# A change to a kernel

A Trainium2 kernel in raw Bass. Each change is traced through the code before it is run; then its result is given, and at the end why.

## The inputs

From the reference program:

~~~python
D_MODEL = 1024
BATCH = 1
SEQ = 512
DEPTH = 2
CHUNK = 64
HEAD_DIM = 64
CONV_WIDTH = 4
ROPE_THETA = 10000.0
EPS = 1e-6
N_BRANCH = 4
LRU_WIDTH = D_MODEL
LRU_BLOCKS = D_MODEL // HEAD_DIM
LRU_BLOCK = LRU_WIDTH // LRU_BLOCKS
LRU_C = 8.0
SSD_WIDTH = D_MODEL
SSD_HEAD_DIM = 64
SSD_HEADS = SSD_WIDTH // SSD_HEAD_DIM
SSD_GROUPS = 2
SSD_STATE = 128
SSD_CONV_CH = SSD_WIDTH + 2 * SSD_GROUPS * SSD_STATE
SWA_HEADS = D_MODEL // HEAD_DIM
SWA_KV_HEADS = 4
SWA_WIDTH = SWA_HEADS * HEAD_DIM
SWA_KV_WIDTH = SWA_KV_HEADS * HEAD_DIM
WINDOW = 128
WINDOW_CHUNKS = WINDOW // CHUNK
DIFF_HEADS = D_MODEL // (2 * HEAD_DIM)
DIFF_WIDTH = DIFF_HEADS * 2 * HEAD_DIM
Q_BLOCK = 128
IN_SIZES = (LRU_WIDTH, LRU_WIDTH,
            SSD_WIDTH, SSD_CONV_CH, SSD_HEADS,
            SWA_WIDTH, SWA_KV_WIDTH, SWA_KV_WIDTH, SWA_WIDTH,
            DIFF_WIDTH, DIFF_WIDTH, DIFF_WIDTH, DIFF_WIDTH,
            N_BRANCH * D_MODEL)
D_IN = sum(IN_SIZES)
~~~

The reference program's inputs, by name, type and shape:

~~~text
x: float32 [1, 512, 1024]
pre_norm_g: float32 [2, 1024]
w_in: float32 [2, 1024, 15376]
b_merge: float32 [2, 4096]
lru_conv_w: float32 [2, 4, 1024]
lru_conv_b: float32 [2, 1024]
lru_w_r: float32 [2, 16, 64, 64]
lru_b_r: float32 [2, 1024]
lru_w_i: float32 [2, 16, 64, 64]
lru_b_i: float32 [2, 1024]
lru_lambda: float32 [2, 1024]
ssd_conv_w: float32 [2, 4, 1536]
ssd_conv_b: float32 [2, 1536]
ssd_dt_bias: float32 [2, 16]
ssd_a_log: float32 [2, 16]
ssd_d: float32 [2, 16]
ssd_norm_g: float32 [2, 1024]
swa_sinks: float32 [2, 16]
diff_lq1: float32 [2, 64]
diff_lk1: float32 [2, 64]
diff_lq2: float32 [2, 64]
diff_lk2: float32 [2, 64]
diff_norm_g: float32 [2, 128]
w_branch: float32 [2, 4, 1024, 1024]
w_out: float32 [2, 1024, 1024]
post_norm_g: float32 [2, 1024]
~~~

## The kernel

This version passes the check below. Parts that the changes do not touch are left out, as marked.

~~~python
import math
from contextlib import ExitStack
import numpy as np
import concourse.bass as bass
from concourse import mybir
F32 = mybir.dt.float32
F16 = mybir.dt.float16
BF16 = mybir.dt.bfloat16
ACT = mybir.ActivationFunctionType
ALU = mybir.AluOpType
AX = mybir.AxisListType.X
P = 128
D = 1024
S = 512
L = 2
KT = D // P
ST = S // P
HD = 64
PW = 256
EPS = 1e-6
WS = 64.0
IWS = 1.0 / WS
NS = 2
NB = 2
NEG = -1e30
C_XA, C_GA, C_Z, C_XBC = 0, D, 2 * D, 3 * D
C_DT = C_XBC + D + 512
C_QC = C_DT + 16
C_KC, C_VC, C_GC = C_QC + D, C_QC + D + 256, C_QC + D + 512
C_QD = C_GC + D
C_KD, C_VD, C_GD, C_MG = C_QD + D, C_QD + 2 * D, C_QD + 3 * D, C_QD + 4 * D
PANELS = []
# ... lines 33 to 39 left out
def _merge(n):
    out = []
    for c in range(4):
        out += [("mg", 4 * n + c, "in", C_MG + n * D + PW * c), ("br", 4 * n + c, "br", PW * c)]
    return out
# ... lines 45 to 53 left out
NP = len(PANELS)
SLOT = {(k, i): p for p, (k, i, _, _) in enumerate(PANELS)}
VECTOR_FREES = {"ga", "z", "gc", "gd", "br"}
ROPES = ["kc"] + ["qc"] * 4 + ["qd", "kd"] * 4
SSD_SLOT = [16, 17, 18, 19, 21, 22, 23, 24]
SSD_END = {20: 0, 25: 1}
SWA0 = SLOT[("qc", 0)] + 2
DIFF0 = SLOT[("qd", 0)] + 4
DIFF_END = {DIFF0 + 4 * h + 4: h for h in range(4)}
CONV_SLOTS = [p for p in range(NP) if PANELS[p][0] in ("xa", "conv")]
def product_steps(p):
    if DIFF0 <= p < DIFF0 + 16 or SWA0 <= p < SWA0 + 8:
        return 10, 13
    if p in SSD_SLOT:
        return 8, 12
    if p in SSD_END:
        return 8, 14
    if p == SLOT[("conv", 10)]:
        return 8, 15
    return 8, 12
def freed_by_vector(tile):
    return PANELS[tile // 2][0] in VECTOR_FREES
def act_frees(tile):
    return sum(not freed_by_vector(t) for t in range(tile + 1))
def dve_frees(tile):
    return sum(freed_by_vector(t) for t in range(tile + 1))
def transposed_before(p):
    return sum(2 for q in range(p - 1) if PANELS[q][0] == "conv" and PANELS[q][1] != 10)
def gate_writes(tile):
    return sum(PANELS[t // 2][0] in ("ga", "z", "gc", "gd", "mg") for t in range(tile))
def gate_uses(tile):
    return sum(PANELS[t // 2][0] in ("ga", "z", "gc", "gd") for t in range(tile + 1))
def conv_tiles(p):
    return 2 * sum(q < p for q in CONV_SLOTS)
K_ID, K_TRI, K_ONES, K_COS, K_SIN = 0, 128, 256, 384, 896
K_KEPT = 1408
K_STRICT, K_ML, K_MR, K_N = 1408, 1536, 1664, 1920
A_G, A_BM, A_CW, A_CB, A_BR, A_BI, A_LAM, A_N = 0, 8, 40, 72, 80, 88, 96, 104
B_CW, B_CB, B_NG, B_DG, B_N = 0, 48, 60, 68, 69
R_DTB, R_AL, R_D, R_SINK, R_LQ, R_LI, R_N = 0, 16, 32, 48, 64, 320, 322
def program(nc, x, w_in, w_branch, w_out, w_r, w_i, cols_a, cols_b, rows, post_g, consts, out):
    ctx = ExitStack()
    with ctx:
        def sb(name, shape, dt=F32):
            return ctx.enter_context(nc.sbuf_tensor(name, shape, dt))
        xres = sb("xres", [P, ST, D])
        hT = sb("hT", [P, 2, KT, S], F16)
        M = sb("M", [P, 8, S])
        ys = sb("ys", [P, 2, 4096])
        X = sb("X", [P, 11264])
        Y = sb("Y", [P, 8416])
        stage = sb("stage", [P, NS, KT, PW])
        wsp = sb("wsp", [P, NB, 2, KT, PW], F16)
        G = sb("G", [P, 2, S])
        T = sb("T", [P, 1032])
        K = sb("K", [P, K_KEPT])
# ... lines 110 to 116 left out
        PS = ctx.enter_context(nc.psum_tensor("PS", [P, 8, 512], F32))
# ... lines 118 to 121 left out
        def half(b, part):
            return ys[:, b, 2048 * part:2048 * part + 2048].bitcast(F16).rearrange("p (t s) -> p t s", s=S)
        Y_HI = [half(0, 0), half(1, 0)]
        Y_LO = [half(0, 1), half(1, 1)]
# ... lines 126 to 129 left out
        BT = X[:, 0:1024].rearrange("p (g s) -> p g s", g=2)
        CT = X[:, 1024:2048].rearrange("p (g s) -> p g s", g=2)
# ... lines 132 to 136 left out
        sy = X[:, 4096:4608].rearrange("p (e u n) -> p e u n", e=2, u=2)
        def pair(at):
            return [X[:, at + 1024 * b:at + 1024 * b + 1024].rearrange("p (u s) -> p u s", u=2) for b in range(2)]
        qD, kD, gD = pair(0), pair(2048), pair(4096)
        vD = [X[:, 6144 + 1024 * b:7168 + 1024 * b].rearrange("p (c n) -> p c n", c=ST) for b in range(2)]
        rraw, rswap, rcos = (X[:, 8192 + 1024 * b:9216 + 1024 * b].rearrange("p (u s) -> p u s", u=2) for b in range(3))
        kC = Y[:, 0:1024].rearrange("p (u s) -> p u s", u=2)
        kCs = Y[:, 1024:2048].rearrange("p (u s) -> p u s", u=2)
        vC = Y[:, 2048:3072].rearrange("p (c n) -> p c n", c=ST)
        qC = [Y[:, 3072 + 1024 * b:4096 + 1024 * b].rearrange("p (u s) -> p u s", u=2) for b in range(2)]
        gC = [Y[:, 5120 + 1024 * b:6144 + 1024 * b].rearrange("p (u s) -> p u s", u=2) for b in range(2)]
        wbd = Y[:, 3072:5120].rearrange("p (t r n) -> p t r n", t=8, r=2)
        dtw = Y[:, 2048:2176].rearrange("p (k n) -> p k n", k=KT)
# ... lines 150 to 185 left out
        names = ["next_in", "wbd_zero", "wbd_in", "post_in",
# ... lines 187 to 189 left out
                 "dtw_hi", "dtw_lo", "dt_raw", "sp_in", "sp_exp", "dta_ready", "cs_done", "cs_ready", "dec_ready", "lru_par",
                 "conv_done", "lru_gates", "lru_a", "lru_v", "lru_w", "lru_a2", "lru_vv", "lru_ww", "lru_beta", "lru_bw",
                 "lru_y", "y_hi", "y_lo", "conv_tanh", "conv_silu", "xt_done", "xt_read",
                 "rope_dma", "rope_sin", "rope_done", "kswap",
                 "ssd_tri", "ssd_x", "ssd_g", "ssd_exp", "ssd_mt", "ssd_y", "ssd_out", "ssd_st", "ssd_ss", "ssd_norm", "ssd_T",
                 "yb_hi", "yb_lo", "sw_zero", "sw_s", "sw_m", "sw_e", "sw_n", "sw_T", "sw_Ta", "sw_Tv", "sw_o", "sw_y",
                 "lam_e", "df_s", "df_m", "df_e", "df_a", "df_T", "df_Tr", "df_o", "df_or", "df_ss", "df_sq", "df_n", "df_nT", "df_y",
                 "m_acc", "m_hi", "m_lo", "fin_ss", "fin_sum", "fin_y", "x_pool", "x_dve", "dta16_ready"]
        s = {n: ctx.enter_context(nc.semaphore(n)) for n in kept + names}
        load = [s["load0"], s["load1"]]
        def panel_source(p, of_layer):
            kind, i, which, c0 = PANELS[p]
            if which == "in":
                src = w_in[bass.ds(of_layer, 1), :, c0:c0 + PW]
            elif which == "br":
                src = w_branch[bass.ds(of_layer * 4 + i // 4, 1), :, c0:c0 + PW]
            else:
                src = w_out[bass.ds(of_layer, 1), :, c0:c0 + PW]
            return src.rearrange("a (k p) n -> p (a k) n", p=P)
        def load_first(sp, of_layer, landed):
            sp.dma_start(rowsA, cols_a[bass.ds(of_layer, 1)].rearrange("a r p -> (a r) p")).then_inc(landed, 16)
            sp.dma_start(rowsB, cols_b[bass.ds(of_layer, 1)].rearrange("a r p -> (a r) p")).then_inc(landed, 16)
            sp.dma_start(stage[:, 0], panel_source(0, of_layer)).then_inc(landed, 16)
            sp.dma_start(dtw, w_in[bass.ds(of_layer, 1), :, C_DT:C_DT + 16].rearrange("a (k p) n -> p (a k) n", p=P))\
                .then_inc(landed, 16)
            sp.dma_start(rowp[:, :], rows[bass.ds(of_layer, 1)].rearrange("a b n -> (a b) n").to_broadcast([P, R_N]))\
                .then_inc(landed, 16)
            sp.dma_start(stage[:, 1], panel_source(1, of_layer)).then_inc(landed, 16)
        with nc.Block() as block:
            @block.sync
            def _(sp):
                for q in range(ST):
                    sp.dma_start(xres[:, q, :], x[0, q * P:q * P + P, :]).then_inc(s["x_in"], 16)
                sp.dma_start(K[:, :], consts[:, 0:K_KEPT]).then_inc(s["consts_in"], 16)
                sp.dma_start(Y[:, 0:K_N - K_KEPT], consts[:, K_KEPT:K_N]).then_inc(s["consts_in"], 16)
                load_first(sp, 0, s["first_in"])
                sp.wait_ge(s["first_in"], 96)
                sp.wait_ge(s["consts_in"], 32)
                sp.wait_ge(s["x_in"], 64)
            @block.scalar
            def _(act):
                act.wait_ge(s["x_in"], 64)
                for q in range(ST):
                    act.activation(M[:, 2 * q:2 * q + 2, :].rearrange("p a b -> p (a b)"), xres[:, q, :], ACT.Square,
                                   accum_out=nss[:, q:q + 1])
            @block.vector
            def _(dve):
                dve.memset(eps, EPS)
                dve.wait_ge(s["consts_in"], 32)
                dve.tensor_copy(strict16, Y[:, 0:P])
                dve.tensor_copy(masks[:, :], Y[:, P:4 * P])
                dve.tensor_copy(tri16, tri)
# ... lines 242 to 246 left out
        def _(sp):
            def load_panel(p):
                sp.wait_ge(s["lo_done"], p - NS + 1)
                sp.dma_start(stage[:, p % NS], panel_source(p, layer)).then_inc(load[p % NS], 16)
            sp.wait_ge(s["wbd_zero"], 1)
            for r, w in enumerate((w_r, w_i)):
                for o in range(2):
                    sp.dma_start(wbd[HD * o:HD * o + HD, :, r, HD * o:HD * o + HD],
                                 w[bass.ds(layer, 1)].rearrange("a (t o) i j -> o i (a t) j", o=2)[o])\
                        .then_inc(s["wbd_in"], 16)
            for p in range(2, NP):
                load_panel(p)
            sp.wait_ge(s["y_lo"], 32)
            sp.dma_start(pg, post_g[bass.ds(layer, 1)].rearrange("a b n -> (a b) n").to_broadcast([P, D]))\
                .then_inc(s["post_in"], 16)
            sp.wait_ge(s["lo_done"], NP)
            load_first(sp, layer * -1 + 1, s["next_in"])
            sp.wait_ge(s["next_in"], 96)
        @block.tensor
        def _(pe):
            def mm(o, a, b, start, stop):
                return pe.matmul(o, a, b, start=start, stop=stop, skip_group_check=True)
            def wait_bank(tile):
                if tile >= 4:
                    if freed_by_vector(tile - 4):
                        pe.wait_ge(s["dve_free"], dve_frees(tile - 4))
                    else:
                        pe.wait_ge(s["act_free"], act_frees(tile - 4))
# ... lines 275 to 288 left out
            def beside(p, step):
                between_at, middle_at = product_steps(p)
                if step == between_at:
                    between(p)
                if step == middle_at:
                    middle(p)
# ... lines 295 to 325 left out
            def before(p):
# ... lines 327 to 346 left out
                if SWA0 <= p < SWA0 + 8:
                    for e in range(2):
                        n = 2 * (p - SWA0) + e
                        j, i = divmod(n, 4)
                        if n == 0:
                            pe.wait_ge(s["kswap"], 32)
                            pe.wait_ge(s["yb_hi"], 8)
                            pe.wait_ge(s["yb_lo"], 8)
                        if i == 0:
                            pe.wait_ge(s["rope_done"], 2 + j)
                        if n >= 2:
                            pe.wait_ge(s["sw_y"], n - 1)
                        k0 = HD if i else P
                        for r in range(4):
                            at = HD * (r % 2)
                            keys = (kC if j % 2 == r % 2 else kCs)[at:at + HD, j // 2, (i - 1) * P + k0:(i + 1) * P]
                            o = PS[:, 4 + 2 * e + r % 2, PW * (r // 2) + k0:PW * (r // 2) + PW]
                            mm(o, qC[j % 2][at:at + HD, r // 2, i * P:i * P + P], keys, True, False)
                            if i:
                                mm(o[:, 0:HD], maskQ[at:at + HD], maskK[at:at + HD, HD:P], False, True)
                            last = mm(o[:, PW - HD - k0:PW - k0], maskQ[at:at + HD], maskK[at:at + HD, PW - HD:PW], False, True)
                        last.then_inc(s["sw_s"], 1)
                if DIFF0 <= p < DIFF0 + 16:
                    for e in range(2):
                        n = 2 * (p - DIFF0) + e
                        h2, u, i = n // 8, (n // 4) % 2, n % 4
                        if n % 8 == 0:
                            pe.wait_ge(s["rope_done"], 7 + 2 * h2)
                        if n == 0:
                            pe.wait_ge(s["sw_y"], 16)
                        if n >= 2:
                            pe.wait_ge(s["df_or"], n - 1)
                        if n % 8 < 2 and h2 > 1:
                            pe.wait_ge(s["df_y"], 2 * h2 - 2)
                        if n % 8 in (2, 3) and h2 > 0:
                            pe.wait_ge(s["df_y"], 2 * h2)
                        for t in range(2):
                            at = HD * t
                            o = PS[:, 4 + 2 * e + t, 0:(i + 1) * P]
                            mm(o, qD[h2 % 2][at:at + HD, u, i * P:i * P + P], kD[h2 % 2][at:at + HD, u, 0:(i + 1) * P], True, False)
                            last = mm(o[:, i * P + HD:i * P + P], maskQ[at:at + HD], maskK[at:at + HD, P + HD:PW], False, True)
                        last.then_inc(s["df_s"], 1)
            def between(p):
                if p == 0:
                    pe.wait_ge(s["dtw_hi"], 1)
                    pe.wait_ge(s["dtw_lo"], 1)
                    for q in range(ST):
                        for k in range(KT):
                            o = PS[:, 4, 16 * q:16 * q + 16]
                            mm(o, hT[:, 0, k, q * P:q * P + P], dtws[:, 0, k, :], k == 0, False)
                            mm(o, hT[:, 0, k, q * P:q * P + P], dtws[:, 1, k, :], False, False)
                            last = mm(o, hT[:, 1, k, q * P:q * P + P], dtws[:, 0, k, :], False, k == KT - 1)
                    last.then_inc(s["dt_raw"], 1)
                if p == 1:
                    pe.wait_ge(s["dta_ready"], 1)
                    d = dta.rearrange("p c j -> p (c j)")
                    mm(PS[:, 5, 0:64], tri, d, True, True)
                    mm(PS[:, 6, 0:64], ones, d, True, True).then_inc(s["cs_done"], 1)
                if p in SSD_SLOT:
                    q = SSD_SLOT.index(p)
                    g, c = divmod(q, 4)
                    pe.wait_ge(s["ssd_mt"], q + 1)
                    pe.wait_ge(s["ssd_x"], q + 1)
                    for j in range(8):
                        mm(PS[:, 4, HD * j:HD * j + HD], est[:, j, :], xdt[:, j, :], True, True)
                    if c > 0:
                        pe.wait_ge(s["ssd_st"], 3 * g + c)
                        last = mm(PS[:, 6, :], CT[:, g, c * P:c * P + P], state.rearrange("p j n -> p (j n)"), True, True)
                    if c < 3:
                        last = mm(PS[:, 5, :], Bseq[:, c, g * P:g * P + P], xw.rearrange("p j n -> p (j n)"), True, True)
                    last.then_inc(s["ssd_out"], 1)
                if SWA0 <= p < SWA0 + 8:
                    for e in range(2):
                        n = 2 * (p - SWA0) + e
                        pe.wait_ge(s["sw_n"], n + 1)
                        if n == 0:
                            pe.wait_ge(s["sw_zero"], 1)
                        for k in range(4):
                            for b in range(0 if n % 4 else 1, 2):
                                last = pe.transpose(PS[:, 4 + 2 * e + k // 2, PW * (k % 2) + P * b:PW * (k % 2) + P * b + P],
                                                    sE[:, e, k, P * b:P * b + P], ident)
                        last.then_inc(s["sw_T"], 1)
                if DIFF0 <= p < DIFF0 + 16:
                    for e in range(2):
                        n = 2 * (p - DIFF0) + e
                        pe.wait_ge(s["df_a"], n + 1)
                        for b in range(n % 4 + 1):
                            last = pe.transpose(PS[:, 4 + 2 * e, P * b:P * b + P], dA[:, e, P * b:P * b + P], ident)
                        last.then_inc(s["df_T"], 1)
# ... lines 436 to 516 left out
        def _(act):
            chain = [0]
            def link(ins):
                chain[0] += 1
                ins.then_inc(s["act_chain"], 1)
                act.wait_ge(s["act_chain"], chain[0])
            def split_hi(p):
                if p >= NS:
                    act.wait_ge(load[p % NS], 16 * (p // NS))
                if p >= NB:
                    act.wait_ge(s["tile_done"], 2 * (p - NB + 1))
                act.activation(wsp[:, p % NB, 0], stage[:, p % NS], ACT.Copy, scale=WS).then_inc(s["hi_done"], 1)
            def copy(o, i, scale=1.0):
                return act.activation(o, i, ACT.Copy, scale=scale)
            def evacuate(p, u):
# ... lines 532 to 544 left out
                elif kind in ("xa", "conv"):
                    n = conv_tiles(p) + u
                    if n >= 2:
                        act.wait_ge(s["conv_done"], n - 1)
                    copy(xpad[:, u, 3:3 + S], bank, IWS).then_inc(s["act_free"], 1)
                elif kind in ("kc", "qc", "qd", "kd"):
                    n = rope_index(p)
                    if n >= 1:
                        act.wait_ge(s["rope_done"], n)
                    if kind == "qd" and i == 0:
                        act.wait_ge(s["y_lo"], 24)
                    copy(rraw[:, u, :], bank, IWS if kind in ("kc", "kd") else IWS / 8).then_inc(s["act_free"], 1)
                elif kind in ("vc", "vd"):
                    if kind == "vd" and i >= 2:
                        act.wait_ge(s["df_o"], 8 * (i - 1))
                    dst = vC if kind == "vc" else vD[i % 2]
                    copy(dst[:, 2 * u:2 * u + 2, :].rearrange("p c n -> p (c n)"), bank, IWS).then_inc(s["act_free"], 1)
                elif kind == "out":
                    for h in range(2):
                        square = 3072 + PW * (4 * i + 2 * u + h)
                        act.activation(Y[:, square:square + PW], bank[:, PW * h:PW * h + PW], ACT.Square, scale=IWS,
                                       accum_out=part[:, 2 * u + h, i:i + 1])
                    copy(Mseq[:, 2 * u:2 * u + 2, PW * i:PW * i + PW], bank.rearrange("p (h n) -> p h n", h=2), IWS)\
                        .then_inc(s["act_free"], 1)
                if u == 1 and kind in ("kc", "qc", "qd", "kd"):
                    act.wait_ge(s["act_free"], act_frees(2 * p + 1))
                    for a, b in ((0, 32), (32, 0), (64, 96), (96, 64)):
                        act.dma_start(rswap[a:a + 32], rraw[b:b + 32]).then_inc(s["rope_dma"], 16)
            def before(p):
                if p > 0 and PANELS[p - 1][0] == "vc":
                    act.wait_ge(s["rope_done"], 1)
                    for a, b in ((0, HD), (HD, 0)):
                        act.dma_start(kCs[a:a + HD], kC[b:b + HD]).then_inc(s["kswap"], 16)
                if p > 0 and PANELS[p - 1][0] == "ga":
                    j = PANELS[p - 1][1]
                    act.wait_ge(s["lru_par"], 1)
# ... lines 581 to 592 left out
                    for u in range(2):
                        t = 2 * j + u
                        act.wait_ge(s["lru_y"], t + 1)
                        copy(Y_HI[0][:, t, :], hbuf[:, u, :]).then_inc(s["y_hi"], 1)
                if p > 0 and PANELS[p - 1][0] == "conv":
                    for u in range(2):
# ... lines 599 to 634 left out
                        link(act.activation(dE[:, e, 1, 0:nk], PS[:, 5 + 2 * e, 0:nk], ACT.Exp, bias=dm[:, e, 1:2],
                                            accum_out=dsum[:, e, 1:2]))
                        act.activation(dsum[:, e], dsum[:, e], ACT.Copy).then_inc(s["df_e"], 1)
                if p in DIFF_END:
                    act.wait_ge(s["df_ss"], DIFF_END[p] + 1)
                    act.activation(dss, dss, ACT.Sqrt, scale=1.0 / P, bias=eps).then_inc(s["df_sq"], 1)
            def between(p):
                if p == 0:
                    act.wait_ge(s["sp_in"], 1)
                    link(act.activation(ea, rowp[:, R_AL:R_AL + 16], ACT.Exp))
                    act.activation(spw[:, 2, :], spw[:, 1, :], ACT.Exp).then_inc(s["sp_exp"], 1)
                    act.wait_ge(s["lam_e"], 1)
                    act.activation(lsum, lsum, ACT.Exp).then_inc(s["lam_e"], 1)
                if p == 1:
                    act.wait_ge(s["cs_done"], 1)
                    act.wait_ge(s["cs_ready"], 1)
                    act.activation(ecs.rearrange("p c j -> p (c j)"), PS[:, 5, 0:64], ACT.Exp)
                    link(act.activation(cdec.rearrange("p c j -> p (c j)"), PS[:, 6, 0:64], ACT.Exp))
                    act.activation(dend.rearrange("p c j -> p (c j)"), dend.rearrange("p c j -> p (c j)"), ACT.Exp)\
                        .then_inc(s["dec_ready"], 1)
                if SWA0 <= p < SWA0 + 8:
                    for e in range(2):
                        n = 2 * (p - SWA0) + e
                        k0 = 0 if n % 4 else P
                        act.wait_ge(s["sw_T"], n + 1)
                        if n >= 2:
                            act.wait_ge(s["sw_o"], n - 1)
                        copy(sPT[:, e, 2:4, k0:PW], PS[:, 5 + 2 * e, :].rearrange("p (k n) -> p k n", k=2)[:, :, k0:PW])\
                            .then_inc(s["sw_Ta"], 1)
                if DIFF0 <= p < DIFF0 + 16:
                    for e in range(2):
                        n = 2 * (p - DIFF0) + e
                        nk = (n % 4 + 1) * P
                        act.wait_ge(s["df_T"], n + 1)
                        if n >= 2:
                            act.wait_ge(s["df_o"], n - 1)
                        copy(dPT[:, e, 0:nk], PS[:, 4 + 2 * e, 0:nk]).then_inc(s["df_Tr"], 1)
# ... lines 672 to 744 left out
        def _(dve):
            chain = [0]
            def link(ins):
                chain[0] += 1
                ins.then_inc(s["dve_chain"], 1)
                dve.wait_ge(s["dve_chain"], chain[0])
            def stt(o, a, c, b, op0, op1):
                return dve.scalar_tensor_tensor(out=o, in0=a, scalar=c, in1=b, op0=op0, op1=op1)
            def tt(o, a, b, op):
                return dve.tensor_tensor(o, a, b, op)
            def split_lo(p):
                dve.wait_ge(s["hi_done"], p + 1)
                stt(wsp[:, p % NB, 1].rearrange("p k n -> p (k n)"), stage[:, p % NS].rearrange("p k n -> p (k n)"), WS,
                    wsp[:, p % NB, 0].rearrange("p k n -> p (k n)"), ALU.mult, ALU.subtract).then_inc(s["lo_done"], 1)
            def convolve(u, weights, col, step, bias):
                w = [weights[:, col + step * k:col + step * k + 1] for k in range(4)]
                link(dve.tensor_scalar(cbuf[:, u, :], xpad[:, u, 3:3 + S], w[3], bias, ALU.mult, ALU.add))
                for k in (2, 1):
                    link(stt(cbuf[:, u, :], xpad[:, u, k:k + S], w[k], cbuf[:, u, :], ALU.mult, ALU.add))
                stt(cbuf[:, u, :], xpad[:, u, 0:S], w[0], cbuf[:, u, :], ALU.mult, ALU.add).then_inc(s["conv_done"], 1)
                dve.wait_ge(s["conv_done"], conv_count[0] + 1)
                conv_count[0] += 1
            conv_count = [0]
            def evacuate(p, u):
# ... lines 769 to 771 left out
                if kind in ("ga", "z", "gc", "gd"):
# ... lines 773 to 778 left out
                    else:
                        dst, g, b = (gC if kind == "gc" else gD)[i % 2][:, u, :], G[:, u], bank
                    stt(dst, g, 1.0, b, ALU.add, ALU.mult).then_inc(s["dve_free"], 1)
                elif kind in ("xa", "conv"):
                    dve.wait_ge(s["act_free"], act_frees(tile))
# ... lines 784 to 792 left out
                elif kind == "br":
# ... lines 794 to 797 left out
                    else:
                        n = 2 * (i - 4) + u
                        if n >= 2:
                            dve.wait_ge(s["m_acc"], n - 1)
                        dst = T[:, S * u:S * u + S]
                    stt(dst, G[:, u], 1.0, bank, ALU.add, ALU.mult).then_inc(s["dve_free"], 1)
                if u == 1 and kind in ("kc", "qc", "qd", "kd"):
                    dve.wait_ge(s["act_free"], act_frees(2 * p + 1))
                    link(tt(rcos, rraw, cosT.unsqueeze(1).to_broadcast([P, 2, S]), ALU.mult))
            def softplus():
                v, na, e, r, u, q, t, rl, sp_ = (spw[:, i, :] for i in range(9))
                link(dve.tensor_scalar(na, v, -1.0, None, ALU.mult))
                link(tt(na, na, v, ALU.min))
                dve.tensor_scalar(rl, v, 0.0, None, ALU.max).then_inc(s["sp_in"], 1)
                dve.wait_ge(s["sp_in"], 1)
                dve.wait_ge(s["sp_exp"], 1)
                link(dve.tensor_scalar(r, e, 2.0, None, ALU.add))
                link(dve.reciprocal(r, r))
                link(tt(u, e, r, ALU.mult))
                link(tt(q, u, u, ALU.mult))
                link(dve.tensor_scalar(t, q, 1.0 / 13, None, ALU.mult))
                for k in (11, 9, 7, 5, 3):
                    link(stt(t, t, 1.0 / k, q, ALU.add, ALU.mult))
                link(stt(t, t, 1.0, u, ALU.add, ALU.mult))
                link(stt(sp_, t, 2.0, rl, ALU.mult, ALU.add))
                return sp_
            def scores_in(p):
                if SWA0 <= p < SWA0 + 8:
                    for e in range(2):
# ... lines 827 to 830 left out
                        m, d = (v[:, e].rearrange("p (b s) -> p b s", b=2) for v in (sm, sd))
                        dve.wait_ge(s["sw_s"], n + 1)
                        scores = PS[:, 4 + 2 * e:6 + 2 * e, :].rearrange("p b (s n) -> p b s n", s=2)[:, :, :, k0:PW]
                        link(dve.tensor_reduce(m, scores, AX, ALU.max))
# ... lines 835 to 848 left out
            def before(p):
                if p > 0 and PANELS[p - 1][0] == "ga":
                    j = PANELS[p - 1][1]
                    for u in range(2):
                        t = 2 * j + u
                        dve.wait_ge(s["lru_a2"], t + 1)
                        stt(vbuf[:, u, :], rbuf[:, u, :], 1.0, vbuf[:, u, :], ALU.add, ALU.mult).then_inc(s["lru_vv"], 1)
                        dve.wait_ge(s["lru_w"], t + 1)
                        stt(wbuf[:, u, :], wbuf[:, u, :], 1.0, cbuf[:, u, :], ALU.add, ALU.mult).then_inc(s["lru_ww"], 1)
                    for u in range(2):
                        t = 2 * j + u
# ... lines 860 to 864 left out
                if p > 0 and PANELS[p - 1][0] == "conv":
                    i = PANELS[p - 1][1]
                    for u in range(2):
                        n = conv_tiles(p - 1) + u - 8
                        dve.wait_ge(s["conv_tanh"], n + 1)
                        if i >= 8:
                            dst = (BT if i == 8 else CT)[:, u, :]
                            link(stt(dst, rbuf[:, u, :], 1.0, cbuf[:, u, :], ALU.add, ALU.mult))
                            dve.tensor_scalar(dst, dst, 0.5, None, ALU.mult).then_inc(s["conv_silu"], 1)
                        else:
                            if n >= 6:
                                dve.wait_ge(s["xt_done"], n - 3)
                            stt(wbuf[:, u, :], rbuf[:, u, :], 1.0, cbuf[:, u, :], ALU.add, ALU.mult).then_inc(s["conv_silu"], 1)
                if p > 0 and PANELS[p - 1][0] in ("kc", "qc", "qd", "kd"):
                    kind, i = PANELS[p - 1][0:2]
                    n = rope_index(p - 1)
                    dst = {"kc": kC, "qc": qC[i % 2], "qd": qD[i % 2], "kd": kD[i % 2]}[kind]
                    if kind == "qc" and i >= 2:
                        dve.wait_ge(s["sw_s"], 4 * (i - 1))
                    if kind in ("qd", "kd") and i >= 2:
                        dve.wait_ge(s["df_s"], 8 * (i - 1))
                    if kind == "qc" and i == 0:
                        dve.wait_ge(s["ssd_out"], 8)
                    dve.wait_ge(s["rope_sin"], n + 1)
                    tt(dst, rcos, rswap, ALU.add).then_inc(s["rope_done"], 1)
                if p in SSD_SLOT:
                    q = SSD_SLOT.index(p)
                    dve.wait_ge(s["ssd_g"], q + 1)
# ... lines 893 to 1006 left out
            def after(p):
                if PANELS[p][0] == "br" and PANELS[p][1] >= 12:
                    i = PANELS[p][1] - 12
                    for u in range(2):
                        dve.wait_ge(s["m_hi"], 2 * i + u + 1)
                        stt(Y_LO[0][:, 2 * i + u, :], M[:, 2 * i + u, :], 1.0 / P, Y_HI[0][:, 2 * i + u, :], ALU.mult, ALU.subtract)\
                            .then_inc(s["m_lo"], 1)
# ... lines 1014 to 1046 left out
            for q in range(ST):
                stt(Mseq[:, q, :], Mseq[:, q, :], rin[:, q:q + 1], pg, ALU.mult, ALU.mult).then_inc(s["fin_y"], 1)
                if q >= 2:
                    dve.wait_ge(s["fin_y"], q + 1)
                    tt(xres[:, q, :], xres[:, q, :], Mseq[:, q, :], ALU.add).then_inc(s["x_dve"], 1)
        @block.gpsimd
        def _(pool):
            def tt(o, a, b, op):
                return pool.tensor_tensor(o, a, b, op)
            def rope(p):
                n = rope_index(p)
                pool.wait_ge(s["rope_dma"], 64 * (n + 1))
                tt(rswap, rswap, sinT.unsqueeze(1).to_broadcast([P, 2, S]), ALU.mult).then_inc(s["rope_sin"], 1)
            def triangle(q):
                g, c = divmod(q, 4)
                if q == 0:
                    pool.wait_ge(s["dta16_ready"], 1)
                    pool.wait_ge(s["lru_gates"], 8)
                else:
                    pool.wait_ge(s["ssd_g"], q)
                for part16 in range(2):
                    tt(dtri[:, part16], tri16.unsqueeze(1).to_broadcast([P, 8, P]),
                       dta16[:, part16, c, 8 * g:8 * g + 8].unsqueeze(2).to_broadcast([P, 8, P]), ALU.mult)\
                        .then_inc(s["ssd_tri"], 1)
            pool.memset(wbd.rearrange("p t r n -> p (t r n)"), 0.0).then_inc(s["wbd_zero"], 1)
            for p in range(NP):
                if p > 0 and PANELS[p - 1][0] == "ga":
                    j = PANELS[p - 1][1]
                    for u in range(2):
                        t = 2 * j + u
                        pool.wait_ge(s["lru_a"], t + 1)
                        pool.wait_ge(s["lru_v"], t + 1)
                        tt(rbuf[:, u, :], abuf[:, u, :], abuf[:, u, :], ALU.mult).then_inc(s["lru_a2"], 1)
                    pool.wait_ge(s["lru_beta"], j + 1)
                    for u in range(2):
                        t = 2 * j + u
                        pool.wait_ge(s["lru_ww"], t + 1)
                        tt(wbuf[:, u, :], wbuf[:, u, :], vbuf[:, u, :], ALU.mult).then_inc(s["lru_bw"], 1)
                    for u in range(2):
                        t = 2 * j + u
                        pool.wait_ge(s["y_hi"], t + 1)
                        tt(Y_LO[0][:, t, :], hbuf[:, u, :], Y_HI[0][:, t, :], ALU.subtract).then_inc(s["y_lo"], 1)
                if p in SSD_SLOT:
                    q = SSD_SLOT.index(p)
                    g, c = divmod(q, 4)
                    if q > 0:
                        pool.wait_ge(s["ssd_out"], q)
                        pool.wait_ge(s["ssd_y"], q)
                    if c == 0:
                        pool.wait_ge(s["xt_read"], 6 + 4 * g)
                        pool.wait_ge(s["dec_ready"], 1)
                        pool.wait_ge(s["dta_ready"], 1)
                    xv = xs[g][:, c, :].rearrange("p (j n) -> p j n", j=8)
                    def head(v):
                        return v.unsqueeze(2).to_broadcast([P, 8, HD])
                    hs = slice(8 * g, 8 * g + 8)
                    tt(xdt, xv, head(dtv[:, c, hs]), ALU.mult).then_inc(s["pool_chain"], 1)
                    tt(yt, xv, head(rowp[:, R_D + 8 * g:R_D + 8 * g + 8]), ALU.mult)
                    pool.wait_ge(s["pool_chain"], q + 1)
                    tt(xw, xdt, head(dend[:, c, hs]), ALU.mult).then_inc(s["ssd_x"], 1)
                    if q < 7:
                        triangle(q + 1)
                if p + 1 == SSD_SLOT[0]:
                    triangle(0)
                if PANELS[p][0] in ("kc", "qc", "qd", "kd"):
                    rope(p)
                if p == SWA0 - 1:
                    pool.wait_ge(s["ssd_T"], 8)
                    pool.memset(sE[:, :, :, 0:HD], 0.0).then_inc(s["sw_zero"], 1)
                if SWA0 <= p < SWA0 + 8:
                    for e in range(2):
                        n = 2 * (p - SWA0) + e
                        j, i = divmod(n, 4)
                        pool.wait_ge(s["y_hi"], 8 + n + 1)
                        tt(Y_LO[0][:, 2 * j:2 * j + 2, i * P:i * P + P], sy[:, e], Y_HI[0][:, 2 * j:2 * j + 2, i * P:i * P + P],
                           ALU.subtract).then_inc(s["y_lo"], 1)
                if p in DIFF_END:
                    h2 = DIFF_END[p]
                    for u in range(2):
                        pool.wait_ge(s["y_hi"], 24 + 2 * h2 + u + 1)
                        tt(Y_LO[1][:, 2 * h2 + u, :], dy[:, u, :], Y_HI[1][:, 2 * h2 + u, :], ALU.subtract).then_inc(s["y_lo"], 1)
                if PANELS[p][0] == "br" and PANELS[p][1] >= 4:
                    i = PANELS[p][1]
                    for u in range(2):
                        pool.wait_ge(s["dve_free"], dve_frees(2 * p + u))
                        t = 2 * (i % 4) + u
                        tt(M[:, t, :], M[:, t, :], T[:, S * u:S * u + S], ALU.add).then_inc(s["m_acc"], 1)
            for q in range(2):
                pool.wait_ge(s["fin_y"], q + 1)
                tt(xres[:, q, :], xres[:, q, :], Mseq[:, q, :], ALU.add).then_inc(s["x_pool"], 1)
        block_guard.__exit__(None, None, None)
        for n in names:
# ... lines 1139 to 1141 left out
        with nc.Block() as block:
            @block.sync
            def _(sp):
                sp.dma_start(out.rearrange("b (s p) n -> p (b s) n", p=P), xres[:, :, :]).then_inc(s["stored"], 16)
                sp.wait_ge(s["stored"], 16)
def rope_index(p):
    return sum(PANELS[q][0] in ("kc", "qc", "qd", "kd") for q in range(p))
def shape_constants():
    k = np.zeros((P, K_N), np.float32)
    i = np.arange(P)
    k[:, K_ID:K_ID + P] = np.eye(P)
    k[:, K_TRI:K_TRI + P] = i[:, None] <= i[None, :]
    k[:, K_STRICT:K_STRICT + P] = i[:, None] > i[None, :]
    k[:, K_ONES:K_ONES + P] = 1
    inv = (1.0 / (np.float32(10000.0) ** (np.arange(0, HD, 2, dtype=np.float32) / HD))).astype(np.float32)
    ang = (np.arange(S, dtype=np.float32)[None, :] * inv[i % 32][:, None]).astype(np.float32)
    k[:, K_COS:K_COS + S] = np.cos(ang)
    k[:, K_SIN:K_SIN + S] = np.sin(ang) * np.where(i % HD < 32, -1, 1)[:, None]
    for b in (0, HD):
        k[b, K_ML:K_ML + HD] = 1
        k[b + 1, K_ML + HD:K_ML + P] = 1
        k[b, K_MR:K_MR + HD] = NEG
        k[b, K_MR + 192:K_MR + 256] = NEG
        k[b + 1, K_MR:K_MR + P] = NEG
    return k
def kernel(**inputs):
# ... lines 1168 to 1185 left out
    aps = [nc.dram_tensor(n, v.shape, F32, kind="ExternalInput").ap() for n, v in arrays.items()]
    res = nc.dram_tensor("out", (1, S, D), F32, kind="ExternalOutput").ap()
# ... lines 1188 to 1191 left out
~~~

## The check

Each version is built for the chip and then run in the instruction-level simulator with its race detector on. The run must end, and the outputs must be finite and agree with the reference within bounds. A version can fail by a data race, a semaphore race, a deadlock, NaN or inf, wrong values, a read of memory that it has not written, or a refusal by the build. The simulator fills memory that was never written with NaN and refuses most reads of bytes that still belong to an earlier tile.

## Change 1, to the kernel above

~~~diff
--- before.py
+++ after.py
@@ -54,7 +54,7 @@
 NP = len(PANELS)
 SLOT = {(k, i): p for p, (k, i, _, _) in enumerate(PANELS)}
 VECTOR_FREES = {"ga", "z", "gc", "gd", "br"}
-ROPES = ["kc"] + ["qc"] * 4 + ["qd", "kd"] * 4
+ROTATED = ("kc", "qc", "qd", "kd")
 SSD_SLOT = [16, 17, 18, 19, 21, 22, 23, 24]
 SSD_END = {20: 0, 25: 1}
 SWA0 = SLOT[("qc", 0)] + 2
@@ -137,13 +137,18 @@
         sy = X[:, 4096:4608].rearrange("p (e u n) -> p e u n", e=2, u=2)
         def pair(at):
             return [X[:, at + 1024 * b:at + 1024 * b + 1024].rearrange("p (u s) -> p u s", u=2) for b in range(2)]
-        qD, kD, gD = pair(0), pair(2048), pair(4096)
+        gD = pair(4096)
+        def stacked(v):
+            return v.bitcast(F16).rearrange("p (t u s) -> p t u s", t=2, u=2)
+        qD = [stacked(X[:, 1024 * b:1024 * b + 1024]) for b in range(2)]
+        kD = [stacked(X[:, 2048 + 1024 * b:3072 + 1024 * b]) for b in range(2)]
+        kloD = [Y[:, 7168 + 512 * b:7680 + 512 * b].bitcast(F16).rearrange("p (u s) -> p u s", u=2) for b in range(2)]
+        rlo = T[:, 0:512].bitcast(F16).rearrange("p (u s) -> p u s", u=2)
         vD = [X[:, 6144 + 1024 * b:7168 + 1024 * b].rearrange("p (c n) -> p c n", c=ST) for b in range(2)]
         rraw, rswap, rcos = (X[:, 8192 + 1024 * b:9216 + 1024 * b].rearrange("p (u s) -> p u s", u=2) for b in range(3))
-        kC = Y[:, 0:1024].rearrange("p (u s) -> p u s", u=2)
-        kCs = Y[:, 1024:2048].rearrange("p (u s) -> p u s", u=2)
+        kC, kloC = stacked(Y[:, 0:1024]), stacked(Y[:, 1024:2048])
         vC = Y[:, 2048:3072].rearrange("p (c n) -> p c n", c=ST)
-        qC = [Y[:, 3072 + 1024 * b:4096 + 1024 * b].rearrange("p (u s) -> p u s", u=2) for b in range(2)]
+        qC = [stacked(Y[:, 3072 + 1024 * b:4096 + 1024 * b]) for b in range(2)]
         gC = [Y[:, 5120 + 1024 * b:6144 + 1024 * b].rearrange("p (u s) -> p u s", u=2) for b in range(2)]
         wbd = Y[:, 3072:5120].rearrange("p (t r n) -> p t r n", t=8, r=2)
         dtw = Y[:, 2048:2176].rearrange("p (k n) -> p k n", k=KT)
@@ -190,7 +195,7 @@
                  "dtw_hi", "dtw_lo", "dt_raw", "sp_in", "sp_exp", "dta_ready", "cs_done", "cs_ready", "dec_ready", "lru_par",
                  "conv_done", "lru_gates", "lru_a", "lru_v", "lru_w", "lru_a2", "lru_vv", "lru_ww", "lru_beta", "lru_bw",
                  "lru_y", "y_hi", "y_lo", "conv_tanh", "conv_silu", "xt_done", "xt_read",
-                 "rope_dma", "rope_sin", "rope_done", "kswap",
+                 "rope_dma", "rope_sin", "rope_done", "rope_hi", "rope_lo", "rope_stack",
                  "ssd_tri", "ssd_x", "ssd_g", "ssd_exp", "ssd_mt", "ssd_y", "ssd_out", "ssd_st", "ssd_ss", "ssd_norm", "ssd_T",
                  "yb_hi", "yb_lo", "sw_zero", "sw_s", "sw_m", "sw_e", "sw_n", "sw_T", "sw_Ta", "sw_Tv", "sw_o", "sw_y",
                  "lam_e", "df_s", "df_m", "df_e", "df_a", "df_T", "df_Tr", "df_o", "df_or", "df_ss", "df_sq", "df_n", "df_nT", "df_y",
@@ -256,6 +261,19 @@
                         .then_inc(s["wbd_in"], 16)
             for p in range(2, NP):
                 load_panel(p)
+                if PANELS[p - 3][0] in ROTATED and p >= 3:
+                    kind, i = PANELS[p - 3][0:2]
+                    sp.wait_ge(s["rope_hi"], 2 * rope_index(p - 3) + 2)
+                    sp.wait_ge(s["rope_lo"], 2 * rope_index(p - 3) + 2)
+                    for t, (own, other) in enumerate(((slice(0, HD), slice(HD, P)), (slice(HD, P), slice(0, HD)))):
+                        if kind == "kc":
+                            moves = ((kC[other, t], kC[own, t]), (kloC[other, t], kloC[own, t]))
+                        elif kind == "kd":
+                            moves = ((kD[i % 2][other, t], kD[i % 2][own, t]),)
+                        else:
+                            moves = (((qC if kind == "qc" else qD)[i % 2][other, t], rlo[own]),)
+                        for o, a in moves:
+                            sp.dma_start(o, a).then_inc(s["rope_stack"], 16)
             sp.wait_ge(s["y_lo"], 32)
             sp.dma_start(pg, post_g[bass.ds(layer, 1)].rearrange("a b n -> (a b) n").to_broadcast([P, D]))\
                 .then_inc(s["post_in"], 16)
@@ -349,19 +367,20 @@
                         n = 2 * (p - SWA0) + e
                         j, i = divmod(n, 4)
                         if n == 0:
-                            pe.wait_ge(s["kswap"], 32)
                             pe.wait_ge(s["yb_hi"], 8)
                             pe.wait_ge(s["yb_lo"], 8)
                         if i == 0:
-                            pe.wait_ge(s["rope_done"], 2 + j)
+                            pe.wait_ge(s["rope_stack"], stacked_after(1 + j))
                         if n >= 2:
                             pe.wait_ge(s["sw_y"], n - 1)
                         k0 = HD if i else P
                         for r in range(4):
                             at = HD * (r % 2)
-                            keys = (kC if j % 2 == r % 2 else kCs)[at:at + HD, j // 2, (i - 1) * P + k0:(i + 1) * P]
+                            keys = slice((i - 1) * P + k0, (i + 1) * P)
+                            q = qC[j % 2][:, r % 2, r // 2, i * P:i * P + P]
                             o = PS[:, 4 + 2 * e + r % 2, PW * (r // 2) + k0:PW * (r // 2) + PW]
-                            mm(o, qC[j % 2][at:at + HD, r // 2, i * P:i * P + P], keys, True, False)
+                            mm(o, q, kC[:, j % 2, j // 2, keys], True, False)
+                            mm(o, q[at:at + HD], kloC[at:at + HD, j % 2, j // 2, keys], False, False)
                             if i:
                                 mm(o[:, 0:HD], maskQ[at:at + HD], maskK[at:at + HD, HD:P], False, True)
                             last = mm(o[:, PW - HD - k0:PW - k0], maskQ[at:at + HD], maskK[at:at + HD, PW - HD:PW], False, True)
@@ -371,7 +390,7 @@
                         n = 2 * (p - DIFF0) + e
                         h2, u, i = n // 8, (n // 4) % 2, n % 4
                         if n % 8 == 0:
-                            pe.wait_ge(s["rope_done"], 7 + 2 * h2)
+                            pe.wait_ge(s["rope_stack"], stacked_after(6 + 2 * h2))
                         if n == 0:
                             pe.wait_ge(s["sw_y"], 16)
                         if n >= 2:
@@ -383,7 +402,9 @@
                         for t in range(2):
                             at = HD * t
                             o = PS[:, 4 + 2 * e + t, 0:(i + 1) * P]
-                            mm(o, qD[h2 % 2][at:at + HD, u, i * P:i * P + P], kD[h2 % 2][at:at + HD, u, 0:(i + 1) * P], True, False)
+                            q, keys = qD[h2 % 2][:, t, u, i * P:i * P + P], slice(0, (i + 1) * P)
+                            mm(o, q, kD[h2 % 2][:, t, u, keys], True, False)
+                            mm(o, q[at:at + HD], kloD[h2 % 2][at:at + HD, u, keys], False, False)
                             last = mm(o[:, i * P + HD:i * P + P], maskQ[at:at + HD], maskK[at:at + HD, P + HD:PW], False, True)
                         last.then_inc(s["df_s"], 1)
             def between(p):
@@ -547,7 +568,7 @@
                     if n >= 2:
                         act.wait_ge(s["conv_done"], n - 1)
                     copy(xpad[:, u, 3:3 + S], bank, IWS).then_inc(s["act_free"], 1)
-                elif kind in ("kc", "qc", "qd", "kd"):
+                elif kind in ROTATED:
                     n = rope_index(p)
                     if n >= 1:
                         act.wait_ge(s["rope_done"], n)
@@ -566,15 +587,11 @@
                                        accum_out=part[:, 2 * u + h, i:i + 1])
                     copy(Mseq[:, 2 * u:2 * u + 2, PW * i:PW * i + PW], bank.rearrange("p (h n) -> p h n", h=2), IWS)\
                         .then_inc(s["act_free"], 1)
-                if u == 1 and kind in ("kc", "qc", "qd", "kd"):
+                if u == 1 and kind in ROTATED:
                     act.wait_ge(s["act_free"], act_frees(2 * p + 1))
                     for a, b in ((0, 32), (32, 0), (64, 96), (96, 64)):
                         act.dma_start(rswap[a:a + 32], rraw[b:b + 32]).then_inc(s["rope_dma"], 16)
             def before(p):
-                if p > 0 and PANELS[p - 1][0] == "vc":
-                    act.wait_ge(s["rope_done"], 1)
-                    for a, b in ((0, HD), (HD, 0)):
-                        act.dma_start(kCs[a:a + HD], kC[b:b + HD]).then_inc(s["kswap"], 16)
                 if p > 0 and PANELS[p - 1][0] == "ga":
                     j = PANELS[p - 1][1]
                     act.wait_ge(s["lru_par"], 1)
@@ -635,6 +652,18 @@
                         link(act.activation(dE[:, e, 1, 0:nk], PS[:, 5 + 2 * e, 0:nk], ACT.Exp, bias=dm[:, e, 1:2],
                                             accum_out=dsum[:, e, 1:2]))
                         act.activation(dsum[:, e], dsum[:, e], ACT.Copy).then_inc(s["df_e"], 1)
+                if p > 0 and PANELS[p - 1][0] in ROTATED:
+                    kind, i = PANELS[p - 1][0:2]
+                    dst = {"kc": kC, "qc": qC[i % 2], "qd": qD[i % 2], "kd": kD[i % 2]}[kind]
+                    if kind == "qc" and i >= 2:
+                        act.wait_ge(s["sw_s"], 4 * (i - 1))
+                    if kind in ("qd", "kd") and i >= 2:
+                        act.wait_ge(s["df_s"], 8 * (i - 1))
+                    if kind == "qc" and i == 0:
+                        act.wait_ge(s["ssd_out"], 8)
+                    act.wait_ge(s["rope_done"], rope_index(p - 1) + 1)
+                    for t in range(2):
+                        copy(dst[HD * t:HD * t + HD, t], rcos[HD * t:HD * t + HD]).then_inc(s["rope_hi"], 1)
                 if p in DIFF_END:
                     act.wait_ge(s["df_ss"], DIFF_END[p] + 1)
                     act.activation(dss, dss, ACT.Sqrt, scale=1.0 / P, bias=eps).then_inc(s["df_sq"], 1)
@@ -801,8 +830,12 @@
                             dve.wait_ge(s["m_acc"], n - 1)
                         dst = T[:, S * u:S * u + S]
                     stt(dst, G[:, u], 1.0, bank, ALU.add, ALU.mult).then_inc(s["dve_free"], 1)
-                if u == 1 and kind in ("kc", "qc", "qd", "kd"):
+                if u == 1 and kind in ROTATED:
                     dve.wait_ge(s["act_free"], act_frees(2 * p + 1))
+                    n = rope_index(p)
+                    if n >= 1:
+                        dve.wait_ge(s["rope_hi"], 2 * n)
+                        dve.wait_ge(s["rope_lo"], 2 * n)
                     link(tt(rcos, rraw, cosT.unsqueeze(1).to_broadcast([P, 2, S]), ALU.mult))
             def softplus():
                 v, na, e, r, u, q, t, rl, sp_ = (spw[:, i, :] for i in range(9))
@@ -875,18 +908,10 @@
                             if n >= 6:
                                 dve.wait_ge(s["xt_done"], n - 3)
                             stt(wbuf[:, u, :], rbuf[:, u, :], 1.0, cbuf[:, u, :], ALU.add, ALU.mult).then_inc(s["conv_silu"], 1)
-                if p > 0 and PANELS[p - 1][0] in ("kc", "qc", "qd", "kd"):
-                    kind, i = PANELS[p - 1][0:2]
+                if p > 0 and PANELS[p - 1][0] in ROTATED:
                     n = rope_index(p - 1)
-                    dst = {"kc": kC, "qc": qC[i % 2], "qd": qD[i % 2], "kd": kD[i % 2]}[kind]
-                    if kind == "qc" and i >= 2:
-                        dve.wait_ge(s["sw_s"], 4 * (i - 1))
-                    if kind in ("qd", "kd") and i >= 2:
-                        dve.wait_ge(s["df_s"], 8 * (i - 1))
-                    if kind == "qc" and i == 0:
-                        dve.wait_ge(s["ssd_out"], 8)
                     dve.wait_ge(s["rope_sin"], n + 1)
-                    tt(dst, rcos, rswap, ALU.add).then_inc(s["rope_done"], 1)
+                    tt(rcos, rcos, rswap, ALU.add).then_inc(s["rope_done"], 1)
                 if p in SSD_SLOT:
                     q = SSD_SLOT.index(p)
                     dve.wait_ge(s["ssd_g"], q + 1)
@@ -1068,8 +1093,22 @@
                     tt(dtri[:, part16], tri16.unsqueeze(1).to_broadcast([P, 8, P]),
                        dta16[:, part16, c, 8 * g:8 * g + 8].unsqueeze(2).to_broadcast([P, 8, P]), ALU.mult)\
                         .then_inc(s["ssd_tri"], 1)
+            def rotated_lo(p):
+                kind, i = PANELS[p][0:2]
+                n = rope_index(p)
+                pool.wait_ge(s["rope_hi"], 2 * n + 2)
+                if kind in ("qc", "qd"):
+                    pool.wait_ge(s["rope_stack"], stacked_after(n - 1))
+                hi = {"kc": kC, "qc": qC[i % 2], "qd": qD[i % 2], "kd": kD[i % 2]}[kind]
+                for t in range(2):
+                    own = slice(HD * t, HD * t + HD)
+                    dst = {"kc": kloC[own, t], "qc": rlo[own], "qd": rlo[own], "kd": kloD[i % 2][own]}[kind]
+                    tt(dst, rcos[own], hi[own, t], ALU.subtract).then_inc(s["rope_lo"], 1)
+                    pool.wait_ge(s["rope_lo"], 2 * n + 1 + t)
             pool.memset(wbd.rearrange("p t r n -> p (t r n)"), 0.0).then_inc(s["wbd_zero"], 1)
             for p in range(NP):
+                if p > 0 and PANELS[p - 1][0] in ROTATED:
+                    rotated_lo(p - 1)
                 if p > 0 and PANELS[p - 1][0] == "ga":
                     j = PANELS[p - 1][1]
                     for u in range(2):
@@ -1108,7 +1147,7 @@
                         triangle(q + 1)
                 if p + 1 == SSD_SLOT[0]:
                     triangle(0)
-                if PANELS[p][0] in ("kc", "qc", "qd", "kd"):
+                if PANELS[p][0] in ROTATED:
                     rope(p)
                 if p == SWA0 - 1:
                     pool.wait_ge(s["ssd_T"], 8)
@@ -1144,8 +1183,10 @@
             def _(sp):
                 sp.dma_start(out.rearrange("b (s p) n -> p (b s) n", p=P), xres[:, :, :]).then_inc(s["stored"], 16)
                 sp.wait_ge(s["stored"], 16)
+def stacked_after(n):
+    return 64 + 32 * n
 def rope_index(p):
-    return sum(PANELS[q][0] in ("kc", "qc", "qd", "kd") for q in range(p))
+    return sum(PANELS[q][0] in ROTATED for q in range(p))
 def shape_constants():
     k = np.zeros((P, K_N), np.float32)
     i = np.arange(P)
~~~

### Trace

1. Hunks in order.
- `ROPES` is replaced by `ROTATED`.
- `qD`, `kD`, `kC`, `qC` become fp16 `[p, t, u, s]` views over their old bytes. `kloC` takes the old `kCs` bytes, `kloD` takes Y 7168:8192, and `rlo` takes T 0:512.
- Semaphore `kswap` goes; `rope_hi`, `rope_lo`, `rope_stack` come.
- SP gains stacking DMAs at `p - 3`.
- PE gains new waits and two score matmuls per head in place of one.
- ACT loses the `kCs` DMAs and gains the hi copies, with the waits on `sw_s`, `df_s`, `ssd_out`.
- DVE waits before `rcos` and now adds in place.
- Pool gains `rotated_lo`. `stacked_after` is added.

2. Shapes. 1024 fp32 words become 2048 fp16 elements = 2*2*512, so `stacked` fits. `kloD` holds 512 words = 1024 fp16 = 2*512, ending at Y 8192 of 8416. `rlo` is the same size and ends at T 512 of 1032. No tensor grows. Two net semaphores are added, and the printed names stay below the 256 on the core, of which some are reserved.

3. Does each matmul read only written bytes, and the right ones? For q with t=0, ACT writes `dst[0:64, 0]` and the DMA writes `[64:128, 0]` from `rlo[0:64]`. For t=1 the halves swap. For kc, both `kC` and `kloC` receive the other half of each t. For kd, `kD` receives it; `kloD` is written by Pool on 0:64 and then 64:128. The full-height product gives qhi*khi + qlo*khi, and the second gives qhi*klo. With j=1, r=0, q hi lies at 0:64, `kC[:, 1, 0]` holds key head 1 in both halves, and `kloC[0:64, 1, 0]` is a DMA copy. With j=0, r=0 the own half of `kloC` serves. DIFF reads `kloD[at:at+HD, u]`, where head t sits. All are covered; the dropped qlo*klo is tiny.

4. PSUM flags. In SWA, r=0 and r=2 share a bank. The start at r=2 clears the bank's bits only after r=0's last matmul, as PE matmuls run in program order by the Trainium skill's page on PSUM. Each new second matmul has start False over the same columns as the first. Could row tiles collide? The 128-row product overlaps both 64-row tiles, and each bank sees only one of those tiles, since `at` is fixed by r%2. No pair of disjoint row tiles meets in a bank.

5. `rope_stack` counts. kc issues 4 DMAs = 64; each later panel issues 2 = 32. Index 1 ends at 96 and index 12 at 448; `stacked_after(12)` = 64+384 = 448. Can a later increment fill an earlier wait? qc1's DMAs need `rope_lo` 6, which Pool raises only after waiting 96. qd0 (5) and kd0 (6) may overlap, but nobody waits for qd0 alone: PE waits 256, the full sum, and qd1's Pool step waits 256 before its own lo. The last PE wait, at h2=3, is 448, so nothing is outstanding when the semaphores are cleared.

6. Does the SP order close a cycle? qc0 at slot c has its DMAs after `load_panel(c+3)`, which needs `lo_done` c+2, meaning splits through c+1. PE wants 96 in `before(c+2)`; those splits feed the product of c+1, already passed. The rope steps of qc0 lie at ACT/DVE/Pool slot c+1. kd0 at DIFF0-3 is issued in SP iteration DIFF0, needing splits through DIFF0-2. At p=2, `PANELS[-1]` is evaluated, but `p >= 3` is false. The chain advances.

7. Pool against ACT. `rotated_lo(p-1)` heads Pool's loop p and waits `rope_hi`, which ACT raises late in `before(p)` after the exponentials. Those need DVE scores of slot p. DVE's rotation needs `rope_sin` from Pool's loop p-1, earlier in Pool's program. In an SSD slot the triangle for p was issued in an earlier loop. Parts of `before` are left out; the printed waits show no return edge to Pool's loop p.

8. `rcos`, `rswap`, `rraw`. The next `rcos` product waits `rope_hi` 2n and `rope_lo` 2n, both readers of the previous sum. Within a panel, `link` precedes the in-place add. ACT refills `rraw` only after `rope_done` n, and the `rswap` DMAs follow that evacuation. ACT raises 2 hi increments per panel and Pool 2 lo. For adjacent qd and kd, ACT's copy is in `before` of kd, ahead of kd's evacuation, so the DVE wait is met.

9. Reuse of q and k. qc2 overwrites `qC[0]` after `sw_s` 4, so n=0..3 are done; qd2 waits `df_s` 8. Pool and the DMAs follow through `rope_hi`, so `kloD` and the other halves are also behind those waits. The waits moved off DVE: DVE still waits `sw_s` n+1 for its scores. `ssd_out` now guards the ACT write of `qC`. First use of each region by ACT is behind `rope_done`, which carries DVE's earlier order.

10. `rlo` in T. SP reads it, and the next Pool write for a q panel waits `stacked_after(n-1)`. Other printed users are the br destination `T[:, S*u:...]` and its Pool add. Can a br evacuation overwrite `rlo` before its DMA ends? Panel order is partly left out. qc3's stack is awaited by PE in `before(SWA0+6)`, qd3's at DIFF0+12; a br tile later than those is ordered through PE and `tile_done`. A br tile between a q panel and its scores would be exposed; SWA0 and DIFF0 offsets suggest qc/gc pairs and qd,kd,vd,gd groups with none between. Pool's own br reads precede its later `rope` product, whose `rope_sin` leads through DVE's `rope_done` and ACT's `rope_hi` to Pool's wait ahead of the `rlo` write.

11. Y 7168:8192 and Y 1024:2048. The owners of the first are in the left-out alias lines. Printed neighbours end at 7168 (`gC`, the squares). `pg`'s place is left out, but its load waits `y_lo` 32, after all DIFF scores. `kloC` is written about a panel earlier than `kCs` was; nothing printed reads those bytes then.

12. Legality. Pool subtracts fp32 and fp16 in SBUF at partition 0 or 64, 64 partitions, no PSUM. ACT copies likewise. Same-dtype DMAs go on SP. Pool's two halves lie on different cores, and a wait follows each. All legal.

13. Forecast. No fault follows from the printed lines. The riskiest new access is the `rlo` DMA read of T; the wait on `stacked_after(n-1)` in Pool and PE's stack waits close it. Residual doubt lies in hidden aliases of Y and T and hidden panel order.

Verdict before the run: it passes the check (chance of passing: 75 in 100).

### Result

The version passed the check.

## Why change 1 passed

A near version failed with a data race:

~~~text
RaceCondition: Serialization hazard (Pool instruction with Q7 core 0 reading SBUF partitions 64-79 then Pool instruction with Q7 core 4 reading SBUF partitions 64-79): the earlier instruction is Pool instruction #33 and engine Pool is only synchronized with Pool instructions through #31 when the current instruction issues; two Q7 cores both reading, or both writing, the same 16 SBUF partitions at the same time can corrupt data and hang the Pool engine (seen on trn2 hardware). Make the Pool engine wait for the earlier instruction's completion before it issues the current one.
Earlier instruction:
[cut]
~~~

From that version to this one:

~~~diff
--- before.py
+++ after.py
@@ -1105,4 +1105,5 @@
                     dst = {"kc": kloC[own, t], "qc": rlo[own], "qd": rlo[own], "kd": kloD[i % 2][own]}[kind]
                     tt(dst, rcos[own], hi[own, t], ALU.subtract).then_inc(s["rope_lo"], 1)
+                    pool.wait_ge(s["rope_lo"], 2 * n + 1 + t)
             pool.memset(wbd.rearrange("p t r n -> p (t r n)"), 0.0).then_inc(s["wbd_zero"], 1)
             for p in range(NP):
~~~

The easiest place to break is Pool order inside `rotated_lo`. Its `t = 1` subtraction reads `rcos[own]` and `hi[own, t]` from partition 64. By the message, which names Q7 core 0 on partitions 64-79, cores count from the operand's start. So both halves run on cores 0-3, and the second touches partitions that a start-0 instruction such as `rope`'s `tt(rswap, ...)` gives to cores 4-7.

The near version lacked `pool.wait_ge(s["rope_lo"], 2 * n + 1 + t)`. Its message shows instruction #33 with core 0 on 64-79, then core 4 on the same partitions, with Pool synchronized only through #31. The earlier one fits the `t = 1` half; the later is likely a full-height Pool read, since the message is cut. The deciding rule is the message's: two cores may not read, or write, the same 16 partitions unordered.

The wait closes both sides. At `t = 0` it demands `2 * n + 1`, so the earlier start-0 work is finished before the start-64 half issues. The skill's GPSIMD page counts completion over all eight cores, idle ones included. At `t = 1` it demands `2 * n + 2` before anything later. That page also says consecutive Pool instructions are no barrier between cores. Chip behaviour of this version: not run.

The trace in hindsight. Step 12 touched the deciding line with "a wait follows each", but did not say what it prevents. Its words "Pool's two halves lie on different cores" are false: with starts 0 and 64 and 64 partitions each, both halves use cores 0-3. The recounted sums of step 5 hold: 64 + 32 * 12 = 448 and `stacked_after(6)` = 256. Steps 7, 10 and 11 rested on left-out lines of `before`, the panel order and the aliases of Y. The pass settles, for the simulator, the open doubts about T and Y.

To carry over. When a change adds a Pool compute instruction that starts at a nonzero partition, count its cores from that start and check for a completion wait both before and after it against Pool instructions that start elsewhere and cover the same partitions.
